# A change to a kernel

A Trainium2 kernel in raw Bass. Each change is traced through the code before it is run; then its result is given, and at the end why.

## The inputs

From the reference program:

~~~python
D_MODEL = 2048
BATCH = 1
SEQ = 256
DEPTH = 2
DEC_BATCH = 8
DEC_SEQ = 4
PAST_LEN = 2048
PAGE_SIZE = 128
EXPAND = 2
D_INNER = EXPAND * D_MODEL
N_AB = (DEPTH + 1) // 2
N_C = DEPTH // 2
CHUNK = 64
EPS = 1e-6
GLA_WIDTH = D_INNER // 2
GLA_HEADS = 4
GLA_DK = GLA_WIDTH // 2 // GLA_HEADS
GLA_DV = GLA_WIDTH // GLA_HEADS
GLA_QK = GLA_HEADS * GLA_DK
GLA_LOWRANK = 16
GLA_GATE_TEMP = 16.0
ML_WIDTH = D_INNER // 2
ML_HEADS = 4
ML_DK = ML_WIDTH // 2 // ML_HEADS
ML_DV = ML_WIDTH // ML_HEADS
ML_QK = ML_HEADS * ML_DK
ML_CONV = 4
AB_SPLITS = (GLA_QK, GLA_QK, GLA_WIDTH, GLA_WIDTH, GLA_LOWRANK,
             ML_QK, ML_QK, ML_WIDTH, ML_WIDTH, ML_WIDTH, ML_HEADS, ML_HEADS)
AB_IN = 2 * GLA_QK + 2 * GLA_WIDTH + GLA_LOWRANK + 2 * ML_QK + 3 * ML_WIDTH + 2 * ML_HEADS
SSD_HEAD_DIM = 64
SSD_HEADS = D_INNER // SSD_HEAD_DIM
SSD_GROUPS = 8
SSD_HPG = SSD_HEADS // SSD_GROUPS
SSD_STATE = 128
SSD_CONV = 4
SSD_CONV_DIM = D_INNER + 2 * SSD_GROUPS * SSD_STATE
~~~

The reference program's inputs, by name, type and shape:

~~~text
x_prompt: float32 [1, 256, 2048]
x_sample: float32 [8, 4, 2048]
state_gla: float32 [1, 8, 4, 256, 512]
state_mlstm_c: float32 [1, 8, 4, 256, 512]
state_mlstm_n: float32 [1, 8, 4, 256]
state_mlstm_m: float32 [1, 8, 4]
state_mlstm_conv: float32 [1, 8, 3, 2048]
state_ssm: float32 [1, 8, 64, 64, 128]
state_ssm_conv: float32 [1, 8, 3, 6144]
norm_ab: float32 [1, 2048]
w_in_ab: float32 [1, 2048, 14360]
gla_w_a2: float32 [1, 16, 1024]
gla_b_a: float32 [1, 1024]
gla_norm: float32 [1, 2048]
mlstm_conv_w: float32 [1, 4, 2048]
mlstm_conv_b: float32 [1, 2048]
mlstm_b_i: float32 [1, 4]
mlstm_b_f: float32 [1, 4]
mlstm_norm: float32 [1, 2048]
w_out_ab: float32 [1, 4096, 2048]
norm_c: float32 [1, 2048]
w_in_c: float32 [1, 2048, 10304]
ssd_conv_w: float32 [1, 4, 6144]
ssd_conv_b: float32 [1, 6144]
ssd_dt_bias: float32 [1, 64]
ssd_a_log: float32 [1, 64]
ssd_d: float32 [1, 64]
ssd_norm: float32 [1, 4096]
w_out_c: float32 [1, 4096, 2048]
final_norm: float32 [2048]
~~~

## The kernel

This version passes the check below. Parts that the changes do not touch are left out, as marked.

~~~python
from contextlib import ExitStack
import concourse.bass as bass
import numpy as np
from concourse import mybir
from concourse.alu_op_type import AluOpType as ALU
F32 = mybir.dt.float32
F32R = mybir.dt.float32r
U32 = mybir.dt.uint32
ACT = mybir.ActivationFunctionType
P = 128
D = 2048
TP, NB, TD = 256, 8, 4
TS = NB * TD
PAIR = 2 * TD
T = TP + TS
S0 = TP
KT = D // P
HD = 4
DK, DV = 256, 512
GW = 256
UK = 4
UNITS = 4
# ... lines 23 to 25 left out
SSD_H, SSD_P, SSD_N, SSD_G = 64, 64, 128, 8
# ... lines 27 to 34 left out
        self.eng, self.sem, self.n = eng, sem, 0
# ... lines 36 to 57 left out
        self.fold = sb("fold", [P, TS])
# ... lines 59 to 68 left out
def load_unit(sp, core, ws, quad, j, src):
    sp.wait_ge(ws["split"], quad * UNITS + (j + 1))
    sp.sem_inc(ws["turns"], 1)
    sp.dma_start(core.w_raw[:, j % RAW], src).then_inc(ws["arrived"][j % RAW], 16)
# ... lines 73 to 109 left out
class NormJob:
    def __init__(self, core, sem, tag, xT, wcol, sq, var, r, tmp, y=None):
        self.core, self.xT, self.wcol, self.y = core, xT, wcol, y
        self.sq, self.var, self.r, self.tmp = sq, var, r, tmp
        self.ready, self.squared, self.scaled, self.high, self.var_ok, self.r0, self.done, self.sq_free, self.total = (
            sem(f"{tag}_{n}") for n in "x_ready squared scaled high variance r_first normed sq_free total".split())
        self.root = sem(f"{tag}_root")
        self.stored = [sem(f"{tag}_x_stored{q}") for q in range(KT // 4)]
    def store(self, sp, dst, q):
        sp.wait_ge(self.ready, 4 * q + 4)
        sp.dma_start(dst[:, 4 * q:4 * q + 4], self.xT[:, 4 * q:4 * q + 4]).then_inc(self.stored[q], 16)
# ... lines 121 to 197 left out
def setup(nc, core, io, scr, ws, gw):
    with ExitStack() as tmp:
        sb = lambda n, s, d=F32: core.sb(n, s, d, tmp)
        sem = lambda n: nc.alloc_semaphore(name="su_" + n)
# ... lines 202 to 214 left out
        rows = lambda ap: ap.rearrange("o (t c) -> (o t) c", c=P)
# ... lines 216 to 223 left out
        def _(sp):
# ... lines 225 to 235 left out
        def _(pool):
# ... lines 237 to 272 left out
            for src, slot, row in plan[6:]:
                pool.dma_start(par[row:row + src.shape[0], slot], src).then_inc(p_in_pool, 16)
            wv = io["w_in_ab"][0].rearrange("(k p) c -> p k c", p=P)
            for c, src, n in ((0, 6144, 16), (32, 14352, 4), (64, 14356, 4)):
                pool.dma_start(gw[0][:, :, c:c + n], wv[:, :, src:src + n]).then_inc(gw_in, 16)
        @block.vector
        def _(dve):
# ... lines 280 to 291 left out
            def masks_and_parameters():
# ... lines 293 to 305 left out
                st.then_wait(dve.tensor_copy(core.fold[:], core.ident[:, 0:TS]))
                for q in range(1, 4):
                    st.then_wait(dve.tensor_tensor(core.fold[:], core.fold[:], core.ident[:, TS * q:TS * q + TS], ALU.add))
# ... lines 309 to 320 left out
        def _(act):
            st = Steps(act, act_s)
            for src, slot, row in plan[:6]:
                act.dma_start(par[row:row + src.shape[0], slot], src).then_inc(p_in, 16)
# ... lines 325 to 332 left out
        def _(pe):
# ... lines 334 to 361 left out
        self.core, self.io, self.out, self.scr, self.g = core, io, out, scr, g
# ... lines 363 to 409 left out
        core, B = self.core, self.core.bank
# ... lines 411 to 432 left out
        core, g, B = self.core, self.g, self.core.bank
# ... lines 434 to 489 left out
UPD = 16
def ab_mixers(nc, core, io, out, scr, g, ws):
    with ExitStack() as tmp:
        sb = lambda n, s, d=F32: core.sb(n, s, d, tmp)
        sem = lambda n: nc.alloc_semaphore(name="ab_" + n)
# ... lines 495 to 500 left out
        state = sb("state", [P, NB, 2, DV])
# ... lines 502 to 508 left out
        v3, k3m = sb("v3", [P, DV], F32R), sb("k3m", [P, 2, DK], F32R)
# ... lines 510 to 519 left out
        dec = sb("decay", [P, 2, NB])
        wn, cw, ncur, acur = sb("norm_w", [P, 4]), sb("conv_w", [P, 4, 5]), sb("n_cur", [P, 2, NB]), sb("a_cur", [P, 3])
        tail = sb("conv_tail", [P, 4, 27])
        names = ("gb_in gb_used proj_free gates_taken qk_used e0 e_exp e_exps e_tanh ml_conv ml_rows_in ml_rows_used tail_rows tail_turned "
                 "tail_copied tail_out att att_done v_turned v_rows k_turned k_rows k_rest den den_read o_psum o_out o_sq rms var_ok r_first "
                 "pstate pstate_out pstate_stored n_psum n_done n_stored upd upd_done o_ready o_stored tanh_o arg dexp states state_rows q_wide "
# ... lines 526 to 532 stand in the diff
        op = OutProj(core, sem, io, scr, ws, False, 0)
        *bufs, _ = rest_buffers(core, "oa", tmp, False, skip)
        gw = sb("out_dt_w", [P, KT, 64])
        cqf = cq[:].rearrange("p m c -> p (m c)")
        op.place([cqf[:, c:c + 2 * T].rearrange("p (m t) -> p m t", t=T) for c in (0, 2 * T)] + [Ek[:], kf[:]], *bufs[:2])
        rest = OutRest(nc, core, sem, io, out, scr, op, gw, *bufs[2:], None)
        block = tmp.enter_context(nc.Block())
        B = core.bank
# ... lines 541 to 547 stand in the diff
            return 6160 + (h * DK, 1024 + h * DK, 2048 + h * DV, 2048 + GW + h * DV, 4096 + h * DV, 4096 + GW + h * DV,
                           6144 + h * DV, 6144 + GW + h * DV)[gr]
        def turns(eng, written_out=False):
            yield (0, 0, 0, None, None, None)
# ... lines 552 to 565 left out
        def load_head(sp, ml, h, q0, first=0):
            for gr in range(first, 8 if ml else 6):
                c0 = source(ml, h, gr)
                for j in range(UNITS):
                    load_unit(sp, core, ws, q0 + gr, j, wv[:, UK * j:UK * j + UK, bass.ds(c0, GW)])
        @block.sync
        def _(sp):
# ... lines 573 to 602 left out
            rest.sync(sp)
        def pool_wait(pool, sm, value):
            pool.wait_ge(sm, value)
            pool.sem_inc(s["pool_w"], 1)
# ... lines 607 to 617 stand in the diff
            pool.dma_start(gb, scr["gcum"][:, bass.ds(h * 2, 2), :]).then_inc(s["gb_in"], 16)
        def load_rows(pool, h):
            if isinstance(h, int) and h == 0:
                pool_wait(pool, s["gb_used"], 4)
            else:
                pool_wait(pool, s["ml_rows_used"], h)
            pool.dma_start(mlb[:], scr["ml_rows"][bass.ds(h, 1), :].partition_broadcast(P)).then_inc(s["ml_rows_in"], 16)
        def scan_dmas(pool, ml, h, H, next_state, next_rows=None):
            if ml:
                pool_wait(pool, s["tail_copied"], h + 1)
                for k, c0 in ((0, 0), (1, 1024)):
                    pool.dma_start(out["mcv_p"][0, 0][:, bass.ds(h * DK + c0, DK)], tailr[0:3, k * DK:(k + 1) * DK]
                                   ).then_inc(s["tail_out"], 16)
                    pool.dma_start(out["mcv_s"][0].rearrange("b t c -> (b t) c")[:, bass.ds(h * DK + c0, DK)],
                                   tailr[3:27, k * DK:(k + 1) * DK]).then_inc(s["tail_out"], 16)
            dst = out["mc_p" if ml else "gla_p"][0, 0]
            pool_wait(pool, s["pstate_out"], H + 1)
            pool.dma_start(dst[bass.ds(h, 1)].rearrange("o (k p) v -> p (o k) v", p=P), pst[:]).then_inc(s["pstate_stored"], 16)
            if ml:
                pool_wait(pool, s["n_done"], h + 1)
                pool.dma_start(out["mn_p"][0, 0][bass.ds(h, 1)], npr).then_inc(s["n_stored"], 16)
                pool.dma_start(out["mn_s"][0].rearrange("b h k -> b (h k)")[:, bass.ds(h * DK, DK)], nout
                               ).then_inc(s["n_stored"], 16)
            pool_wait(pool, s["o_ready"], H + 1)
# ... lines 642 to 660 stand in the diff
            load_rows(pool, 0)
            scan_dmas(pool, 0, 3, 3, (1, 0))
            with pool.Fori(0, 3) as h:
# ... lines 664 to 670 stand in the diff
            pool_wait(pool, s["tail_out"], 64 * 4)
            rest.gpsimd(pool)
        def sample_att(pe, keys, queries):
            for kt in range(2):
                for g in range(4):
                    c = S0 + PAIR * g - 3 * PAIR
                    i = pe.matmul(B[4][TS * g:TS * g + TS, 384:416], keys[:, kt, c:c + TS], queries[:, kt], start=kt == 0, stop=kt == 1)
            return i
        def t_att(pe, ml, h, H):
            pe.wait_ge(s["e0"], H + 1)
            pe.wait_ge(s["upd_done"], H * UPD + 4)
            if not ml:
# ... lines 683 to 685 left out
                for row, n, col, kb, kc, qc in blocks:
                    for kt in range(2):
                        pe.matmul(B[4][row:row + n, col:col + 64], kb[:, kt, kc:kc + n], DD[:, kt, qc:qc + 64],
                                  start=kt == 0, stop=kt == 1)
                sample_att(pe, Ek[:], DD[:, :, G_QI + S0:G_QI + T]).then_inc(s["att"], 1)
            else:
                qv, kv = DD[:, :, 0:T], DD[:, :, T:2 * T]
                for c0, c1, i0, i1, j0 in ((0, 256, 0, 256, 0), (256, 384, 128, 256, 128)):
                    for kt in range(2):
                        pe.matmul(B[4][:, c0:c1], kv[:, kt, j0:j0 + P], qv[:, kt, i0:i1], start=kt == 0, stop=kt == 1)
# ... lines 696 to 705 left out
        def t_krows(pe, ml, h, H):
            pe.wait_ge(s["v_rows"], H + 1)
            for j in range(2):
                for kt in range(2):
                    pe.transpose(B[5][:, (2 * j + kt) * P:(2 * j + kt + 1) * P], kf[:, kt, j * P:(j + 1) * P], core.ident[:])
            for kt in range(2):
                i = pe.transpose(B[6][:, kt * P:(kt + 1) * P], ks4[:, kt], core.ident[:])
            i.then_inc(s["k_turned"], 1)
            pe.wait_ge(s["att_done"], H + 1)
            if ml:
                mm = lambda *a, **k: pe.matmul(*a, skip_group_check=True, **k)
                mm(B[4][:, 0:256], core.ones[:], att[:, 0:256], start=True, stop=False)
                mm(B[4][:, 128:256], core.ones[:], att[:, 256:384], start=False, stop=False)
                mm(B[4][:, S0:T], core.ones[:], att[:, 384:416], start=False, stop=False)
                for kt in range(2):
                    i = mm(B[4][:, S0:T], core.ones[:], qn[:, kt], start=False, stop=kt == 1)
# ... lines 722 to 729 left out
        def t_states(pe, ml, h, H):
            pe.wait_ge(s["q_wide"], H + 1)
            for half in range(2):
                for kt in range(2):
# ... lines 734 to 740 stand in the diff
        def t_pv(pe, ml, h, H):
            pe.wait_ge(s["k_rows"], H + 1)
            if ml:
                pe.wait_ge(s["den_read"], h + 1)
            pe.wait_ge(s["state_rows"], H + 1)
            mm = lambda *a, **k: pe.matmul(*a, skip_group_check=True, **k)
            for f in range(4):
                bk, c = B[4 + f], slice(f * P, (f + 1) * P)
                mm(bk[:, 0:256], vrow[:, 0, c], att[:, 0:256], start=True, stop=False)
                mm(bk[:, 128:256], vrow[:, 1, c], att[:, 256:384], start=False, stop=False)
                mm(bk[:, S0:T], vs[:, c], att[:, 384:416], start=False, stop=False)
                mm(bk[:, S0:T], state_rows(ml)[:, c], core.fold[:], start=False, stop=True).then_inc(s["o_psum"], 1)
        def t_rms(pe, ml, h, H):
            pe.wait_ge(s["o_out"], H * 4 + 4)
            for kt in range(2):
                for j in range(2):
                    i = pe.matmul(B[4 + kt][:, :], krow[:, j, kt * P:(kt + 1) * P], vrow[:, j, :], start=j == 0, stop=j == 1)
            i.then_inc(s["pstate"], 1)
            if ml:
                pe.matmul(B[7][0:1, 0:DK], core.ones[:, 0:1], krow[:, 0, :], start=True, stop=False)
                pe.matmul(B[7][0:1, 0:DK], core.ones[:, 0:1], krow[:, 1, :], start=False, stop=True)
                pe.matmul(B[7][0:NB, DK:2 * DK], core.pseg[:], kfull[:], start=True, stop=True
# ... lines 763 to 781 stand in the diff
        def t_tail(pe, h):
            pe.wait_ge(s["tail_rows"], h + 1)
            pe.wait_ge(s["upd_done"], (h + 4) * UPD + 4)
            for k in range(4):
# ... lines 786 to 793 stand in the diff
                    t_tail(pe, h)
                if i < 4:
                    t_part(pe, i, 1, h, H)
                if i < 2:
                    pe.wait_ge(s["proj_free"], NQ + i + 1)
                else:
                    pe.wait_ge(op.summed, i - 1)
                for j in range(UNITS):
# ... lines 802 to 808 stand in the diff
            for ml, h, q0, sml, sh, H in turns(pe, True):
                if ml is None:
                    t_out(pe, sh, H)
                    continue
                slots = 8 if ml or sml else 6
                for i in range(slots):
                    if ml is not None:
                        pe.wait_ge(s["proj_free"], q0 + i + 1)
                    for j in range(UNITS):
                        if ml is not None:
# ... lines 819 to 828 stand in the diff
                        t_part(pe, i, sml, sh, H)
        def a_evac(act, ml, h, q0, i):
            H = h + (4 if ml else 0)
            act.wait_ge(ws["used"], (q0 + i) * UNITS + 2 * UNITS)
            hz = isinstance(h, int) and h == 0
# ... lines 834 to 860 left out
        def a_part(act, slot, ml, h, H, st):
            if slot == 0:
# ... lines 863 to 866 left out
                act.activation(v3[:], B[7][:, :], ACT.Copy)
# ... lines 868 to 871 left out
                if not (isinstance(H, int) and H == 0):
# ... lines 873 to 880 left out
            if slot == 2:
                if not ml:
                    for f in range(4):
                        act.wait_ge(s["o_psum"], H * 4 + (f + 1))
                        if f == 0 and not (isinstance(H, int) and H == 0):
# ... lines 886 to 891 left out
            if slot == 3:
                act.wait_ge(s["pstate"], H + 1)
                if not (isinstance(H, int) and H == 0):
# ... lines 895 to 911 left out
        def _(act):
            st = Steps(act, s["act"])
            act.sem_inc(s["proj_free"], 2)
            for ml, h, q0, sml, sh, H in turns(act):
                st.restart()
                if ml is None:
                    a_out(act, sh, H, st)
                    continue
                slots = 8 if ml or sml else 6
                for i in range(slots):
                    for j in range(UNITS):
                        if ml is not None:
                            split_hi_unit(act, core, ws, q0 + i + 1, j)
                        if sml is None:
# ... lines 926 to 934 left out
                    if sml is not None and i < (8 if sml else 6):
                        a_part(act, i, sml, sh, H, st)
                if ml == 0:
                    act.wait_ge(s["upd_done"], h * UPD + 4)
                    act.activation(dec[:], samples2(gb[:, :, S0:T])[:, :, :, TD - 1], ACT.Exp, scale=1.0 / 16
# ... lines 940 to 985 left out
        def v_ml_start(dve, h, st):
# ... lines 987 to 996 left out
            st.then_wait(dve.tensor_copy(ncur[:], g["nT"][:, bass.ds(h * 2, 2), :]))
            st.then_wait(dve.tensor_copy(acur[:], g["acol"][:, :, bass.ds(h, 1)].rearrange("p j o -> p (j o)")))
            if not (isinstance(h, int) and h == 0):
# ... lines 1000 to 1015 left out
        def v_ml_args(dve, h):
            dve.wait_ge(s["ml_rows_in"], h * 16 + 16)
            dve.wait_ge(s["o_out"], h * 4 + 16)
            for c0, c1, i0, rows, j in ((0, 256, 0, slice(0, P), 0), (256, 384, 128, slice(0, P), 1), (384, 416, S0, slice(0, P), 2)):
                ins = dve.tensor_scalar(Dm[rows, c0:c1], mlb[rows, R_NM + i0:R_NM + i0 + c1 - c0], acur[rows, j:j + 1], 0.0,
# ... lines 1021 to 1032 left out
        def v_ml_factors(dve, h, st):
# ... lines 1034 to 1038 left out
            for kt in range(2):
                dve.tensor_tensor(samples(qn[:, kt]), samples(qe[:, kt]), ncur[:, kt].unsqueeze(2).broadcast_to([P, NB, TD]), ALU.mult)
# ... lines 1041 to 1045 left out
        def v_tail(dve, h):
            dve.wait_ge(s["tail_turned"], h + 1)
            if not (isinstance(h, int) and h == 0):
                dve.wait_ge(s["tail_out"], h * 64)
            dve.tensor_copy(tailr, B[7][0:27, :]).then_inc(s["tail_copied"], 1)
        def v_part(dve, slot, ml, h, H, st):
            if slot == 0:
# ... lines 1053 to 1055 left out
                else:
# ... lines 1057 to 1060 left out
                    for c, col in enumerate((0, 64, 256, 320)):
                        rows = slice(64 * (c % 2), 64 * (c % 2) + 64)
                        dve.copy_predicated(att[rows, col:col + CH], tri[rows, rows], B[4][rows, col:col + CH])
# ... lines 1064 to 1070 left out
                st.then_wait(dve.tensor_scalar(wn[:], core.parT[:, bass.ds(h * 4 + c0, 4)], 0.5, None, ALU.mult))
            if slot == 1:
# ... lines 1073 to 1076 left out
                dve.tensor_tensor(k3m[:], B[6][:, 0:DK].unsqueeze(1).broadcast_to([P, 2, DK]),
# ... lines 1078 to 1092 left out
            if slot == 3:
# ... lines 1094 to 1100 left out
                if ml:
                    dve.wait_ge(s["n_psum"], h + 1)
                    if not (isinstance(h, int) and h == 0):
                        dve.wait_ge(s["n_stored"], h * 32)
                    dve.tensor_copy(npr, B[7][0:1, 0:DK])
                    dve.scalar_tensor_tensor(nout, g["nrow"][:, bass.ds(h * DK, DK)], g["dcol"][:, bass.ds(h, 1)],
                                             B[7][0:NB, DK:2 * DK], ALU.mult, ALU.add).then_inc(s["n_done"], 1)
                dve.wait_ge(s["r_first"], H + 1)
                st.then_wait(rsqrt_newton(dve, r[:], var[:], t1[:], st))
                for f in range(4):
# ... lines 1111 to 1124 stand in the diff
                op.low_o(dve, c)
            for i in range(OG):
                if i < 4:
                    v_part(dve, i, 1, h, H, st)
                for j in range(UNITS):
# ... lines 1130 to 1136 stand in the diff
            rest.vector(dve)
        @block.vector
        def _(dve):
            st = Steps(dve, s["dve"])
            dve.sem_inc(s["upd_done"], 4)
            dve.memset(att[:], 0.0)
            st.then_wait(dve.memset(cq[:, :, 0:3], 0.0))
            for ml, h, q0, sml, sh, H in turns(dve):
                st.restart()
                if ml is None:
                    v_out(dve, sh, H, st)
                    continue
                if sml is None:
                    g0.vector(dve, None, st)
                for i in range(8 if ml or sml else 6):
                    for j in range(UNITS):
                        if ml is not None:
# ... lines 1154 to 1163 stand in the diff
                            v_gla_factors(dve, h, st)
                        if ml == 0 and (i, j) == (5, 2):
                            v_stacks(dve, ml, h, h, st)
# ... lines 1167 to 1180 left out
                    if sml is not None and i < 4:
                        if i == 0 and sml:
                            v_tail(dve, sh)
                        v_part(dve, i, sml, sh, H, st)
# ... lines 1185 to 1187 left out
                if ml:
                    dve.wait_ge(s["upd_done"], h * UPD + (4 * UPD + 4))
                    st.then_wait(dve.tensor_copy(dec[:], mlb[:, R_DEC:R_N].unsqueeze(1).broadcast_to([P, 2, NB])))
# ... lines 1191 to 1193 left out
OG = D // GW
class OutProj:
    def __init__(self, core, sem, io, scr, ws, last, par0):
        self.core, self.ws, self.last, self.par0 = core, ws, last, par0
# ... lines 1198 to 1208 left out
    def load_weights(self, sp, n, j):
        half, og = (n // OG, n % OG) if isinstance(n, int) else (1, n - OG)
        k = KT * half + UK * j
        load_unit(sp, self.core, self.ws, n + self.q0, j, self.w[:, k:k + UK, bass.ds(og * GW, GW)])
    def chunk(self, c):
        hi, lo = (self.core.xn_hi, self.core.xn_lo) if c < 4 else (self.o2_hi, self.o2_lo)
        k = slice(4 * (c % 4), 4 * (c % 4) + 4)
# ... lines 1216 to 1233 left out
    def project(self, pe, n, j):
        c = self.core
        hi, lo = (c.xn_hi, c.xn_lo) if isinstance(n, int) and n < OG else (self.o2_hi, self.o2_lo)
        if isinstance(n, int) and n % OG == 0:
            pe.wait_ge(self.o_split, j + 4 * (n // OG) + 1)
        par = (n + self.par0) % 2 if isinstance(n, int) else None
# ... lines 1240 to 1247 left out
class OutRest:
    def __init__(self, nc, core, sem, io, out, scr, op, gw, xT, sq, var, r, t1, rows):
        self.nc, self.core, self.io, self.out, self.scr, self.op, self.gw = nc, core, io, out, scr, op, gw
        self.last, self.q0, self.xT, self.sq = op.last, op.q0 + OG, xT, sq
        self.rows = rows
# ... lines 1253 to 1261 left out
    def sync(self, sp):
# ... lines 1263 to 1269 left out
        if self.last:
            for f in range(4):
                for j in range(3):
                    n = 3 * f + j
                    sp.wait_ge(self.y_rows[n % 2], n // 2 + 1)
                    if j < 2:
                        sp.dma_start(out["y_p"][0, j * P:(j + 1) * P, f * 512:(f + 1) * 512], self.rows[:, n % self.RS]
# ... lines 1277 to 1307 left out
        core, norm = self.core, self.norm
        B = core.bank
# ... lines 1310 to 1327 left out
        core = self.core
# ... lines 1329 to 1338 left out
    def raw_rows(self, act, f):
        for j in range(3):
# ... lines 1341 to 1343 left out
            act.activation(self.rows[0:k, n], self.core.bank[5 + j][0:k, :], ACT.Copy).then_inc(self.raw, 1)
# ... lines 1345 to 1349 left out
    def rows_out(self, eng, scaled, n):
        k = P if n % 3 < 2 else TS
        if n < 9:
            eng.wait_ge(self.raw, n + 1)
            src = self.rows[0:k, n]
        else:
            eng.wait_ge(self.turned, n + 1)
            src = self.core.bank[5 + n % 3][0:k, :]
        scaled(self.rows[0:k, n], src, self.norm.r[0:k, 2 * (n % 3):2 * (n % 3) + 1]).then_inc(self.y_rows[n % 2], 1)
    def a_squares(self, act, tiles, n):
        norm = self.norm
        for i in range(2):
# ... lines 1362 to 1365 left out
            act.activation(self.sq[:, slot:slot + 1], self.xT[:, bass.ds(n + i, 1)], ACT.Square).then_inc(norm.squared, 1)
    def scalar(self, act):
        core, ws, q0, norm = self.core, self.op.ws, self.q0, self.norm
# ... lines 1369 to 1406 left out
        core, ws, q0, norm = self.core, self.op.ws, self.q0, self.norm
# ... lines 1408 to 1444 left out
    return o2_hi, o2_lo, xT, sq, var, r, t1, (sb("rows", [P, 12, 512]) if last else None)
# ... lines 1446 to 1450 left out
        self.core, self.io, self.scr, self.g = core, io, scr, g
# ... lines 1452 to 1485 left out
        core, B = self.core, self.core.bank
# ... lines 1487 to 1500 left out
        core, g, B = self.core, self.g, self.core.bank
# ... lines 1502 to 1543 left out
def ssd_mixer(nc, core, io, out, scr, g, ws):
    with ExitStack() as tmp:
        sb = lambda n, s, d=F32: core.sb("ssd_" + n, s, d, tmp)
        sem = lambda n: nc.alloc_semaphore(name="ssd_" + n)
# ... lines 1548 to 1551 left out
        PP = sb("decay", [P, 8, 416])
# ... lines 1553 to 1557 left out
        state, stT = sb("state", [P, NB, 4, SSD_N]), sb("state_turned", [P, 2, 512])
        z = sb("z", [P, 4, T])
        stack, bstack = sb("x_stack", [P, 4, P]), sb("b_stack", [P, 96])
        xw3, xsr = sb("xw3", [96, 512], F32R), sb("x_sample_rows", [P, 512])
# ... lines 1562 to 1569 left out
        irows = spare[:, 1024:1536]
# ... lines 1571 to 1581 left out
        st_in, st_out = [sem(f"state_in{i}") for i in range(2)], [sem(f"state_out{i}") for i in range(2)]
# ... lines 1583 to 1589 left out
        rest = OutRest(nc, core, sem, io, out, scr, op, None, *bufs[2:], rows)
        block = tmp.enter_context(nc.Block())
        B = core.bank
# ... lines 1593 to 1649 left out
        def _(sp):
# ... lines 1651 to 1676 left out
        def pool_wait(pool, sm, value):
            pool.wait_ge(sm, value)
            pool.sem_inc(s["pool_w"], 1)
        rows_of = lambda ap: ap.rearrange("b h p n -> b (h p) n")
        ssm_in, ssm_out = rows_of(io["state_ssm"][0]), rows_of(out["ssm_s"][0])
        def load_state(pool, gg, half):
            for b in range(4 * half, 4 * half + 4):
                pool.dma_start(state[:, b], ssm_in[b, bass.ds(gg * 512, 512), :].rearrange("(q p) n -> p q n", p=P)
                               ).then_inc(st_in[half], 16)
        def store_state(pool, gg, half):
            pool_wait(pool, s["upd"], gg * 8 + (4 * half + 4))
            for b in range(4 * half, 4 * half + 4):
                pool.dma_start(ssm_out[b, bass.ds(gg * 512, 512), :].rearrange("(q p) n -> p q n", p=P), state[:, b]
                               ).then_inc(st_out[half], 16)
        def load_nb(pool, gg):
            pool.dma_start(nb[:], scr["negc"][bass.ds(gg * 8, 8), :].partition_broadcast(P)).then_inc(s["nb_in"], 16)
        def load_we(pool, gg):
            v = scr["we"].rearrange("(a two) t -> two a t", two=2)
            for hh in range(2):
                pool.dma_start(we[64 * hh:64 * hh + 64], v[hh, bass.ds(gg * 4, 4), :].partition_broadcast(64)).then_inc(s["we_in"], 16)
        def store_tails(pool, gg):
            pool_wait(pool, free[0], at("tail_bc", gg - 1)[1] + 1)
            cs = out["scv_s"][0].rearrange("b t c -> (b t) c")
            for o, rows in ((out["scv_p"][0, 0], slice(0, 3)), (cs, slice(3, 27))):
                pool.dma_start(o[:, bass.ds(gg * 512, 512)], tailr[rows, 0:512]).then_inc(s["tail_out"], 16)
                for i in range(2):
                    pool.dma_start(o[:, bass.ds(gg * P + 4096 + 1024 * i, P)], tailr[rows, 512 + P * i:640 + P * i]
                                   ).then_inc(s["tail_out"], 16)
        def pool_scan(pool, G, nxt):
            for half in range(2):
                store_state(pool, G, half)
                if nxt is not None:
                    pool_wait(pool, st_out[half], nxt * 64)
                    load_state(pool, nxt, half)
            if nxt is not None:
                pool_wait(pool, s["we_used"], nxt)
                load_we(pool, nxt)
            pool_wait(pool, s["pst_out"], G + 1)
            pool.dma_start(rows_of(out["ssm_p"][0])[0, bass.ds(G * 512, 512), :].rearrange("(q p) n -> p q n", p=P), pst[:]
                           ).then_inc(s["pst_stored"], 16)
            if nxt is not None:
                store_tails(pool, nxt)
                pool_wait(pool, full[0], at("rms", G)[1] + 1)
                load_nb(pool, nxt)
            pool_wait(pool, s["o_ready"], G + 1)
            pool.dma_start(scr["oT"][:, bass.ds(G * 4, 4)], y[:]).then_inc(s["o_stored"], 16)
        @block.gpsimd
        def _(pool):
# ... lines 1725 to 1727 left out
            load_state(pool, 0, 0)
            load_state(pool, 0, 1)
# ... lines 1730 to 1733 left out
            pool_wait(pool, st_out[0], 64 * NG)
            pool_wait(pool, st_out[1], 64 * NG)
            pool_wait(pool, s["pst_stored"], 16 * NG)
            pool_wait(pool, s["o_stored"], 16 * NG)
            pool_wait(pool, s["tail_out"], 96 * NG)
            rest.gpsimd(pool)
        mm = lambda pe, *a, **k: pe.matmul(*a, skip_group_check=True, **k)
        def t_cb(pe, G):
# ... lines 1742 to 1744 left out
            mm(pe, bk[:, 0:256], bt[:, 0:P], ct[:, 0:TP], start=True, stop=True)
            mm(pe, bk[:, 256:384], bt[:, P:TP], ct[:, P:TP], start=True, stop=True)
            mm(pe, bk[96:128, 384:416], bt[:, S0:T], ct[:, S0:T], start=True, stop=True).then_inc(full_, 1)
# ... lines 1748 to 1768 left out
        def t_state(pe, b, G):
            bk, full_ = fill(f"st{b}")
            wait_free(pe, f"st{b}", G)
            pe.wait_ge(st_in[b // 4], G * 64 + 64)
            for q in range(4):
                i = pe.transpose(bk[:, q * P:(q + 1) * P], state[:, b, q], core.ident[:])
            i.then_inc(full_, 1)
        def t_inter(pe, half, G):
            bk, full_ = fill("inter")
            if half == 0:
                wait_free(pe, "inter", G)
            wait_read(pe, f"st{4 * half + 3}", G)
            for g_ in range(4):
                i = pe.matmul(bk[TS * g_:TS * g_ + TS, :], cwide[:, TS * (4 * half + g_):TS * (4 * half + g_) + TS], turned[g_], start=half == 0, stop=half == 1)
            i.then_inc(full_ if half else s["st_used"], 1)
        def t_update(pe, i, G):
            bk, full_ = fill(f"u{i}")
            wait_free(pe, f"u{i}", G)
            if i == 0:
                wait_read(pe, "brow", G)
            q, half = i % 4, i // 4
            pe.matmul(bk[:, :], xw3[:, q * P:(q + 1) * P], b3m[:, 4 * half:4 * half + 4].rearrange("p b n -> p (b n)"),
                      start=True, stop=True).then_inc(full_, 1)
# ... lines 1792 to 1800 left out
        def t_y(pe, q, G):
# ... lines 1802 to 1807 left out
            halves = [(slice(64 * hh, 64 * hh + 64), 2 * q + hh, slice(128 * q + 64 * hh, 128 * q + 64 * hh + 64)) for hh in range(2)]
            for o, h, c in halves:
                mm(pe, bk[o, 0:256], xdt[:, 0, c], PP[:, h, 0:256], start=True, stop=False)
# ... lines 1811 to 1818 stand in the diff
            bk, full_ = fill(job)
            wait_free(pe, job, gg - 1)
            pe.wait_ge(s["tails"], gg + 1)
            for i, t in enumerate((range(4), range(4, 6))[part]):
# ... lines 1823 to 1829 left out
        T_STEPS = {0: ("x0", "x1"), 1: ("stack", "cb"), 2: ("brow", "st0"), 3: ("st1", "st2"),
                   4: ("st3",), 5: ("u0", "u1", "in0"), 6: ("u2", "u3"), 7: ("st4", "st5"), 8: ("st6",),
                   9: ("st7",), 10: ("u4", "u5", "in1"), 11: ("u6", "u7"), 12: ("y0",), 13: ("pstate", "y1"),
                   14: ("y2",), 15: ("y3",), 18: ("rms",)}
        def t_step(pe, k, G):
            for job in T_STEPS.get(k, ()):
# ... lines 1836 to 1851 left out
                elif job[0] == "u":
                    t_update(pe, int(job[1:]), G)
# ... lines 1854 to 1868 left out
        def _(pe):
# ... lines 1870 to 1891 left out
        def left_over(gg, k):
            return isinstance(gg, int) and gg == NG - 1 and k == 19
# ... lines 1894 to 1907 left out
        def a_step(act, k, G, st):
            if k == 1:
                bk = wait_full(act, "stack", G)
                act.activation(xw3[:], bk[0:96, :], ACT.Copy)
                act.activation(xsr[96:128], bk[96:128, :], ACT.Copy).then_inc(free[at("stack", 0)[0]], 1)
# ... lines 1913 to 1915 left out
            for b in {2: (0,), 3: (1, 2), 4: (3,), 7: (4, 5), 8: (6,), 9: (7,)}.get(k, ()):
# ... lines 1917 to 1925 left out
                for q in range(4):
                    ins = act.activation(state[:, b, q], state[:, b, q], ACT.Copy, scale=we[:, q, e:e + 1])
                if b % 4 == 3:
                    ins.then_inc(s["decayed"], 1)
            if k in (5, 6):
                for q in ((0, 1), (2, 3))[k - 5]:
                    act.wait_ge(s["args"], G * 4 + (q + 1))
                    act.activation(PP[:, 2 * q:2 * q + 2], PP[:, 2 * q:2 * q + 2], ACT.Exp).then_inc(s["exps"], 1)
# ... lines 1934 to 1978 left out
        def _(act):
# ... lines 1980 to 2072 left out
        def v_update(dve, i, G, st):
            q, half = i % 4, i // 4
            bk = wait_full(dve, f"u{i}", G)
            if q == 0:
                dve.wait_ge(s["decayed"], G * 2 + half + 1)
            S = state[:, 4 * half:4 * half + 4, q]
            dve.tensor_tensor(S, S, bk[:].rearrange("p (b n) -> p b n", n=P), ALU.add).then_inc(s["upd"], 1)
            dve.wait_ge(s["upd"], G * 8 + (i + 1))
            dve.sem_inc(free[at(f"u{i}", 0)[0]], 1)
# ... lines 2082 to 2089 left out
        def v_step(dve, k, G, st):
            if k == 0:
                dve.wait_ge(s["gated"], G * 4)
                dve.tensor_copy(cc[:], g["cols"][:, :, bass.ds(G * 8, 8)])
                dve.tensor_scalar(wn[:], core.parT[:, bass.ds(G * 4 + C_SN, 4)], 0.5, None, ALU.mult)
                st.then_wait(dve.tensor_copy(dd[:], core.parT[:, bass.ds(G * 4 + C_D, 4)]))
                v_x(dve, 0, G)
                v_x(dve, 1, G)
            if k == 1:
# ... lines 2099 to 2105 left out
                dve.tensor_tensor(xsr[96:128].rearrange("p (h c) -> p h c", c=64), xsr[96:128].rearrange("p (h c) -> p h c", c=64),
# ... lines 2107 to 2117 left out
            for i in {5: (0, 1), 6: (2, 3), 10: (4, 5), 11: (6, 7)}.get(k, ()):
                v_update(dve, i, G, st)
# ... lines 2120 to 2125 left out
            if k == 11:
                bk = wait_full(dve, "inter", G)
                dve.tensor_tensor(irows.rearrange("p (h c) -> p h c", c=64), bk[:].rearrange("p (h c) -> p h c", c=64),
# ... lines 2129 to 2166 left out
        def _(dve):
# ... lines 2168 to 2171 left out
            for gg, G in turns(dve):
# ... lines 2173 to 2178 left out
                for i in range(SL):
                    for j in range(UNITS):
# ... lines 2181 to 2184 left out
                        if G is None:
                            g1.vector(dve, 4 * i + j, st)
                            if 4 * i + j == 6:
# ... lines 2188 to 2193 stand in the diff
                            v_prep(dve, 4 * i + j, gg, st)
def program(nc, io, out):
    with ExitStack() as ctx:
        ctx.enter_context(nc.allow_non_contiguous_dma(reason="a few columns of gates"))
        core = Core(nc, ctx)
# ... lines 2199 to 2223 left out
def kernel(**inputs):
# ... lines 2225 to 2235 left out
    return tuple(got[f"out_{n}"] for n, _ in _OUTS)
~~~

## The check

Each version is built for the chip and then run in the instruction-level simulator with its race detector on. The run must end, and the outputs must be finite and agree with the reference within bounds. A version can fail by a data race, a semaphore race, a deadlock, NaN or inf, wrong values, a read of memory that it has not written, or a refusal by the build. The simulator fills memory that was never written with NaN and refuses most reads of bytes that still belong to an earlier tile. The race detector takes semaphore waits and drains, with what follows from them, as order. Queue order serves between TensorE's matmuls and transposes, except in the row-tile case below; on another engine it does not order a compute instruction's write after an earlier compute instruction's read, whatever the distance. It also counts as data races, when nothing orders them, two engines on one PSUM bank and 32-partition quadrant, reads included; two matmuls from different row tiles of one tiling mode into one bank and quadrant; and two Pool instructions in which different Q7 cores both read or both write the same 16 partitions, the cores being counted from each operand's start partition. A wait on an engine's compute instruction covers its earlier compute instructions. Most reads of SBUF or PSUM bytes last written under another tensor's name are refused, padding included.

## Change 1, to the kernel above

~~~diff
--- before.py
+++ after.py
@@ -526,7 +526,7 @@
                  "tanh_z sq_sum dve act pool_w").split()
         s = {n: sem(n) for n in names}
         st_in = [sem(f"state_in{b}") for b in range(NB)]
-        st_out = [sem(f"state_out{b}") for b in range(NB)]
+        st_out = [[sem(f"state_out{b}_{kt}") for kt in range(2)] for b in range(NB)]
         tmp.close()
         with ExitStack() as over:
             g0 = Gates0(core, sem, io, out, scr, g, over, ahead, gap)
@@ -541,7 +541,7 @@
         proj_banks = [(B[0], B[1]), (B[2], B[3])]
         wv = io["w_in_ab"][0].rearrange("(k p) c -> p k c", p=P)
         NQ = 4 * 6 + 4 * 8
-        ORDER = tuple(range(0, NB, 2)) + tuple(range(1, NB, 2))
+        SETS = UPD // 4
         def source(ml, h, gr):
             if not ml:
                 return (h * DK, 1024 + h * DK, 2048 + h * DV, 2048 + GW + h * DV, 4096 + h * DV, 4096 + GW + h * DV)[gr]
@@ -607,11 +607,19 @@
         sg_in, sg_out = io["state_gla"][0], out["gla_s"][0]
         sm_in, sm_out = io["state_mlstm_c"][0], out["mc_s"][0]
         tiles_of = lambda ap: ap.rearrange("o (k p) v -> p (o k) v", p=P)
-        def load_state(pool, ml, h, H, b):
-            src = (sm_in if ml else sg_in)[b, bass.ds(h, 1)]
-            if not (isinstance(H, int) and H == 0):
-                pool_wait(pool, st_out[b], H * 16)
-            pool.dma_start(state[:, b], tiles_of(src)).then_inc(st_in[b], 16)
+        def load_states(pool, ml, h, H, n):
+            half, kt = n // 2, n % 2
+            for b in range(half, NB, 2):
+                if not (isinstance(H, int) and H == 0):
+                    pool_wait(pool, st_out[b][kt], H * 16)
+                src = tiles_of((sm_in if ml else sg_in)[b, bass.ds(h, 1)])
+                pool.dma_start(state[:, b, kt], src[:, kt]).then_inc(st_in[b], 16)
+        def store_states(pool, ml, h, H, n):
+            half, kt = n // 2, n % 2
+            for g, b in enumerate(range(half, NB, 2)):
+                pool_wait(pool, s["upd_done"], H * UPD + (4 * n + g + 1 + 4))
+                dst = tiles_of((sm_out if ml else sg_out)[b, bass.ds(h, 1)])
+                pool.dma_start(dst[:, kt], state[:, b, kt]).then_inc(st_out[b][kt], 16)
         def load_gates(pool, h):
             if not (isinstance(h, int) and h == 0):
                 pool_wait(pool, s["gb_used"], h)
@@ -642,19 +650,19 @@
             pool.dma_start(scr["oT"][:, bass.ds(H * 4, 4)], oT[:]).then_inc(s["o_stored"], 16)
             if next_rows is not None:
                 load_rows(pool, next_rows)
-            for b in ORDER:
-                pool_wait(pool, s["upd_done"], H * UPD + (8 * (b % 2) + 4 + b // 2 + 1 + 4))
-                pool.dma_start(tiles_of((sm_out if ml else sg_out)[b, bass.ds(h, 1)]), state[:, b]).then_inc(st_out[b], 16)
+            for n in range(SETS):
+                store_states(pool, ml, h, H, n)
+                if next_state is not None and n > 0:
+                    load_states(pool, *next_state, H + 1, n - 1)
             if next_state is not None:
-                for b in ORDER:
-                    load_state(pool, *next_state, H + 1, b)
+                load_states(pool, *next_state, H + 1, SETS - 1)
         @block.gpsimd
         def _(pool):
             g0.gpsimd(pool)
             load_gates(pool, 0)
             pool_wait(pool, g0.done, 1)
-            for b in range(NB):
-                load_state(pool, 0, 0, 0, b)
+            for n in range(SETS):
+                load_states(pool, 0, 0, 0, n)
             with pool.Fori(0, 3) as h:
                 load_gates(pool, h + 1)
                 scan_dmas(pool, 0, h, h, (0, h + 1))
@@ -664,7 +672,8 @@
                 scan_dmas(pool, 1, h, h + 4, (1, h + 1), h + 1)
             scan_dmas(pool, 1, 3, 7, None)
             for b in range(NB):
-                pool_wait(pool, st_out[b], 16 * 8)
+                for kt in range(2):
+                    pool_wait(pool, st_out[b][kt], 16 * 8)
             pool_wait(pool, s["o_stored"], 16 * 8)
             pool_wait(pool, s["pstate_stored"], 16 * 8)
             pool_wait(pool, s["n_stored"], 32 * 4)
@@ -734,7 +743,7 @@
                     for g in range(4):
                         b = 4 * half + g
                         if kt == 0:
-                            pe.wait_ge(st_in[b], H * 16 + 16)
+                            pe.wait_ge(st_in[b], H * 32 + 32)
                         i = pe.matmul(B[7][TS * g:TS * g + TS, :], q_wide(ml)[:, kt, TS * b:TS * b + TS], state[:, b, kt],
                                       start=half == 0 and kt == 0, stop=half == 1 and kt == 1)
             i.then_inc(s["states"], 1)
@@ -763,19 +772,18 @@
                           ).then_inc(s["n_psum"], 1)
             pe.wait_ge(s["sq_sum"], H + 1)
             pe.matmul(B[6][:, 0:T], core.ones[:], sq[:, 0], start=True, stop=True).then_inc(s["rms"], 1)
-        def t_update(pe, ml, h, H, i0, i1):
-            if i0 == 0:
+        def t_update(pe, ml, h, H, n):
+            if n == 0:
                 pe.wait_ge(s["pstate_out"], H + 1)
                 pe.wait_ge(s["var_ok"], H + 1)
                 if ml:
                     pe.wait_ge(s["n_done"], h + 1)
-            for n in range(-(-i0 // 4), -(-i1 // 4)):
-                half, kt = n // 2, n % 2
-                pe.wait_ge(s["upd_done"], H * UPD + (4 * n + 4))
-                for g in range(4):
-                    rows = slice(TS * g, TS * g + TS)
-                    i = pe.matmul(B[4 + g][:, :], k3m[rows, half, kt * P:(kt + 1) * P], v3[rows, :], start=True, stop=True)
-                i.then_inc(s["upd"], 1)
+            half, kt = n // 2, n % 2
+            pe.wait_ge(s["upd_done"], H * UPD + (4 * n + 4))
+            for g in range(4):
+                rows = slice(TS * g, TS * g + TS)
+                i = pe.matmul(B[4 + g][:, :], k3m[rows, half, kt * P:(kt + 1) * P], v3[rows, :], start=True, stop=True)
+            i.then_inc(s["upd"], 1)
         def t_part(pe, slot, ml, h, H):
             first = (t_att, t_krows, t_pv, t_rms)
             first[slot](pe, ml, h, H)
@@ -786,8 +794,11 @@
                 i = pe.transpose(B[7][0:27, k * P:(k + 1) * P], tail[:, k], core.ident[:])
             i.then_inc(s["tail_turned"], 1)
         def update_at(i, j):
-            t = (i - 3) * UNITS + j - 1
-            return t if 0 <= t < UPD else None
+            return i - 3 if 3 <= i < 3 + SETS and j == 1 else None
+        def update_set(ml, i, j):
+            if ml:
+                return i - 4 if i >= 4 and j == 1 else None
+            return 2 * (i - 4) + j // 2 if 4 <= i < 6 and j % 2 else None
         def t_out(pe, h, H):
             for i in range(OG):
                 if i == 0:
@@ -802,7 +813,7 @@
                     op.project(pe, i, j)
                     u = update_at(i, j)
                     if u is not None:
-                        t_update(pe, 1, h, H, u, u + 1)
+                        t_update(pe, 1, h, H, u)
             rest.tensor(pe)
         @block.tensor
         def _(pe):
@@ -819,10 +830,9 @@
                             project_unit(pe, core, ws, q0 + i, j, core.xn_hi, core.xn_lo, 0, proj_banks[i % 2], True, True)
                         if sml is None:
                             g0.tensor(pe, (i, j))
-                        if sml is not None and 4 <= i < (8 if sml else 6):
-                            n = UPD // ((4 if sml else 2) * UNITS)
-                            u0 = ((i - 4) * UNITS + j) * n
-                            t_update(pe, sml, sh, H, u0, u0 + n)
+                        u = update_set(sml, i, j) if sml is not None else None
+                        if u is not None:
+                            t_update(pe, sml, sh, H, u)
                     if sml is not None and i < 4:
                         if i == 0 and sml:
                             t_tail(pe, sh)
@@ -1111,14 +1121,13 @@
                     ins = dve.scalar_tensor_tensor(oT[:, f], oT[:, f], wn[:, f:f + 1], r[:], ALU.mult, ALU.mult)
                 st.then_wait(ins)
                 dve.tensor_tensor(oT[:], oT[:], tz, ALU.mult).then_inc(s["o_ready"], 1)
-        def v_update(dve, H, i0, i1):
-            for n in range(-(-i0 // 4), -(-i1 // 4)):
-                half, kt = n // 2, n % 2
-                dve.wait_ge(s["upd"], H * (UPD // 4) + (n + 1))
-                for g in range(4):
-                    b = 2 * g + half
-                    dve.scalar_tensor_tensor(state[:, b, kt], state[:, b, kt], dec[:, kt, b:b + 1], B[4 + g][:, :],
-                                             ALU.mult, ALU.add).then_inc(s["upd_done"], 1)
+        def v_update(dve, H, n):
+            half, kt = n // 2, n % 2
+            dve.wait_ge(s["upd"], H * SETS + (n + 1))
+            for g in range(4):
+                b = 2 * g + half
+                dve.scalar_tensor_tensor(state[:, b, kt], state[:, b, kt], dec[:, kt, b:b + 1], B[4 + g][:, :],
+                                         ALU.mult, ALU.add).then_inc(s["upd_done"], 1)
         def v_out(dve, h, H, st):
             v_tail(dve, h)
             for c in range(4):
@@ -1130,7 +1139,7 @@
                     split_lo_unit(dve, core, ws, NQ + i + 1, j)
                     u = update_at(i, j)
                     if u is not None:
-                        v_update(dve, H, u, u + 1)
+                        v_update(dve, H, u)
                     if i == OG - 1:
                         op.low_o(dve, 4 + j)
                 op.add_half(dve, i)
@@ -1154,10 +1163,9 @@
                             split_lo_unit(dve, core, ws, q0 + i + 1, j)
                         if sml is None:
                             g0.vector(dve, (i, j), st)
-                        if sml is not None and 4 <= i < (8 if sml else 6):
-                            n = UPD // ((4 if sml else 2) * UNITS)
-                            u0 = ((i - 4) * UNITS + j) * n
-                            v_update(dve, H, u0, u0 + n)
+                        u = update_set(sml, i, j) if sml is not None else None
+                        if u is not None:
+                            v_update(dve, H, u)
                         if ml == 0 and (i, j) == (4, 1):
                             v_gla_differences(dve, h)
                         if ml == 0 and (i, j) == (5, 1):
@@ -1811,8 +1819,9 @@
             for o, h, c in halves:
                 mm(pe, bk[o, 128:256], xdt[:, 1, c], PP[:, h, 256:384], start=False, stop=True)
             for o, h, c in halves:
-                mm(pe, bk[o, S0:T], xsr[96:128, c], PP[96:128, h, 384:416], start=True, stop=False)
-            i = mm(pe, bk[:, S0:T], irows[:, q * P:(q + 1) * P], core.fold[:], start=False, stop=True)
+                mm(pe, bk[o, S0:T], xsr[:, c], PP[:, h, 384:416], start=True, stop=False)
+            for o, h, c in halves:
+                i = mm(pe, bk[o, S0:T], irows[:, c], core.fold[:], start=False, stop=True)
             i.then_inc(full_, 1)
         def t_tail(pe, part, gg):
             job = ("tail_x", "tail_bc")[part]
@@ -2188,6 +2197,7 @@
                                 dve.wait_ge(g1.done, 1)
                                 dve.memset(cbm[0:96, 384:416], 0.0)
                                 dve.memset(PP[0:96, :, 384:416], 0.0)
+                                dve.memset(xsr[0:96], 0.0)
                         if G is not None and i + j > 0 and not left_over(gg, 4 * i + j):
                             v_step(dve, 4 * i + j, G, st)
                         if gg is not None:
~~~

### Trace

1. Hunks in order.
- `st_out` becomes 8x2 semaphores. `ORDER` goes, and `SETS = 16 // 4 = 4` arrives.
- `load_states` and `store_states` move `state[:, b, kt]` by set `n`, with `half, kt = n // 2, n % 2`.
- `scan_dmas` interleaves stores and loads. The first loads go by set. The closing waits cover each `kt`.
- `t_states` waits `st_in[b]` at `H * 32 + 32`.
- `t_update` and `v_update` take a set number. `update_at` returns a set, and `update_set` is new (banks B[4..7], `upd`, `upd_done`).
- SSD `t_y` reads all of `xsr` and `PP[:, h, 384:416]`, and splits the `irows` matmul into two 64-column parts.
- One `memset(xsr[0:96])` is added.

2. Shapes of the new DMAs. `tiles_of` gives [128, 2, 512], so `src[:, kt]` is [128, 512]. `state[:, b, kt]` is [128, 512], also F32. Partitions come from dim 0 and the last dim is contiguous, so the operands are legal.

3. Which update frees which store? Set n, index g is update number 4n+g+1, on `b = 2 * g + half`. `store_states` enumerates `range(half, NB, 2)`, so g=0 gives b=half and g=3 gives b=6+half, the same mapping. The wait is `H * UPD + (4 * n + g + 1 + 4)`, where the 4 is the initial `dve.sem_inc(s["upd_done"], 4)`. At H=0, n=0, g=0 it is 5, the first DVE increment. At n=3, g=3 it is 20. At H=7, n=3, g=3 it is 112+20=132, the last update. Each store follows its own write.

4. Can the next load overwrite bytes still being stored? For n=1 the pool stores set 1, then calls `load_states(..., H + 1, 0)`, which waits `st_out[b][kt]` at (H+1)*16. Each (b, kt) is stored once per head, so this is the full count of the stores up to H. Set 3 is loaded after the loop. The semaphore is private to one (b, kt), and the next store cannot be issued until the load and its update are done, so no two stores share the count in flight.

5. Can a load of H+1 hit a read of H by PE? `t_states` reads `state` before `t_update` in PE's queue. The DVE update waits `upd`, which covers earlier PE instructions, and the pool waits `upd_done`. That chain closes it. While set n-1 loads, DVE may be updating set n, but those are other bytes (a different kt or a different b parity).

6. Two loads share `st_in[b]`. Partial increments can mix, which is the hazard the Trainium skill describes for DMAs sharing a semaphore. Here the wait is for 32 per head at `kt == 0`, the sum of both full increments: 32 at H=0, 160 at H=4, 256 at H=7. The H+1 load starts only after PE has passed the H wait, through `upd` and `upd_done`. Only the two intended DMAs can meet the value. The wait covers kt=1 as well.

7. Does the pool order deadlock? Store set n needs only DVE updates of head H. Load set n-1 needs a store already issued. Updates of H need no load of H+1. The closing waits are 16*8=128 per (b, kt), and eight stores give 128.

8. Update positions in the output turn. The old t = (i-3)*4+j-1 ran a set only at t=0, 4, 8, 12, hence (3,1), (4,1), (5,1), (6,1). The new `update_at` gives the same four, with `OG` = 8.

9. Update positions in the main loop. Old ML sets ran at (4..7, 0), now at (4..7, 1). Old GLA sets ran at (4,0), (4,2), (5,0), (5,2), now at (4,1), (4,3), (5,1), (5,3). Each of the four sets occurs once. With `sml` = 0 and eight slots, `i < 6` stops extras. PE and DVE call the same function at the same place.

10. Does the shift stall anything? PE at (4,3) waits for `H * UPD + 8`, met by DVE's set 0 at (4,1). PE at (5,3) waits +16, met by DVE at (5,1). Set 0 still waits `pstate_out`, `var_ok` and `n_done`. B[4..7] see nothing else printed in slots 4 to 7. `t_att` and `t_tail` of the next turn wait for the previous head's full count. ACT's `dec` rewrite and DVE's wait `upd_done` for that count after their slot loops.

11. What changes neighbours on DVE? `v_stacks` at (5,2) formerly followed set 3 and now precedes it. `v_gla_differences` and `v_gla_factors` still follow the update of their slot. If `v_stacks` overwrote `k3m`, `v3` or `dec`, or waited on the last `upd_done`, there would be a race or a hang. The printed writers are `a_part` slot 0 for `v3`, `v_part` slot 1 for `k3m`, and the ends of turns for `dec`. The body of `v_stacks` and the ML placements are left out, so a small risk stays.

12. `pool_w` now rises more often. No printed line waits on it. Eight more semaphores are allocated against the 256 on the core, of which some are reserved. The 52 names and the lists make 76 in this block, but the total over all blocks cannot be formed.

13. SSD: who writes `xsr[0:96]`? The added memset does, after `g1.done`, beside the existing memset of `PP[0:96, :, 384:416]`. Group writes touch only `xsr[96:128]`, so the zeros persist. The memset precedes every group's DVE steps, and PE's read in `t_y` follows later DVE work, some of whose waits are in omitted lines.

14. Does `PP[0:96, h, 384:416]` stay finite? ACT applies `Exp` to whole `PP[:, 2 * q:2 * q + 2]`, so 0 becomes 1. Repeated over eight groups without a reset it would reach inf, and inf times the zero of `xsr` is NaN. `cbm[0:96, 384:416]` is also zeroed, which makes sense only for a product over all partitions. That product returns the block to 0 each group. The product line is left out, but the memset points to it.

15. Accumulation in `t_y`. For each half, `start=True` on `bk[o, S0:T]` clears the bank's bits only in that half's two quadrants. Columns 0:256 are already final and keep their data. The `irows[:, c]` matmul then adds with bits set. c = 128q+64hh lands on partitions 64hh, the same elements as the former whole matmul. K is 128 throughout, so there is one row tile, and the two column tiles use disjoint quadrants. `xsr`, `PP`, `irows` and `fold` keep legal shapes, with N=32. The increment is on the last matmul, and matmuls complete in order.

16. Weighing. No fault is found in the printed lines. The riskiest new access is PE's read of `PP[0:96, h, 384:416]` against `xsr[0:96]`, closed by the two zeroed blocks together with the `cbm` zeros. Next comes the early reload of `state[:, b, kt]`, closed by `pool_wait(pool, st_out[b][kt], H * 16)`. What remains is the unseen `v_stacks`, the unseen `PP` product and the semaphore total. The forecast is a pass.

Verdict before the run: it passes the check (chance of passing: 83 in 100).

### Result

The version passed the check. It also gave the right result on a Trainium2 chip.

## Why change 1 passed

A near version failed with a semaphore race:

~~~text
SemaphoreRace: Pool (I-1647) waits for semaphore $168 ab_state_out0 >= 16, which can be met by Pool (I-1578) (incremented it to 16) and also by Pool (I-1614) (incremented it to 32): on hardware the wait may pass after either.
~~~

From that version to this one:

~~~diff
--- before.py
+++ after.py
@@ -527,5 +527,5 @@
         s = {n: sem(n) for n in names}
         st_in = [sem(f"state_in{b}") for b in range(NB)]
-        st_out = [sem(f"state_out{b}") for b in range(NB)]
+        st_out = [[sem(f"state_out{b}_{kt}") for kt in range(2)] for b in range(NB)]
         tmp.close()
         with ExitStack() as over:
@@ -612,5 +612,5 @@
             for b in range(half, NB, 2):
                 if not (isinstance(H, int) and H == 0):
-                    pool_wait(pool, st_out[b], H * 32 + (16 * kt - 16))
+                    pool_wait(pool, st_out[b][kt], H * 16)
                 src = tiles_of((sm_in if ml else sg_in)[b, bass.ds(h, 1)])
                 pool.dma_start(state[:, b, kt], src[:, kt]).then_inc(st_in[b], 16)
@@ -620,5 +620,5 @@
                 pool_wait(pool, s["upd_done"], H * UPD + (4 * n + g + 1 + 4))
                 dst = tiles_of((sm_out if ml else sg_out)[b, bass.ds(h, 1)])
-                pool.dma_start(dst[:, kt], state[:, b, kt]).then_inc(st_out[b], 16)
+                pool.dma_start(dst[:, kt], state[:, b, kt]).then_inc(st_out[b][kt], 16)
         def load_gates(pool, h):
             if not (isinstance(h, int) and h == 0):
@@ -673,5 +673,6 @@
             scan_dmas(pool, 1, 3, 7, None)
             for b in range(NB):
-                pool_wait(pool, st_out[b], 32 * 8)
+                for kt in range(2):
+                    pool_wait(pool, st_out[b][kt], 16 * 8)
             pool_wait(pool, s["o_stored"], 16 * 8)
             pool_wait(pool, s["pstate_stored"], 16 * 8)
~~~

The easiest place to break is the early reload. `scan_dmas` now issues store sets 0 and 1 of a head, then loads set 0 of the next head into bytes that store set 0 may still be reading. `pool_wait(pool, st_out[b][kt], H * 16)` keeps it right: each semaphore counts the stores of one (b, kt). For the load with H=1 only one store has incremented it, so 16 has one meaning. The following store of that half waits for `upd_done` of the next head, which needs the reload first.

The near version had one `st_out[b]` and waited for `H * 32 + (16 * kt - 16)`. For b=0, H=1, kt=0 that is 16. By then the stores of kt=0 and kt=1 had both been issued, and either could bring the count to 16. The message shows this: a wait for `ab_state_out0 >= 16`, with Pool increments to 16 and to 32. The two instructions are likely the set 0 and set 1 stores.

The deciding rule comes from the message and from the Trainium skill's page on DMA: two DMAs in flight on one semaphore can fill each other's count, and queue order gives no completion order. The passing `st_in[b]` is also shared by two DMAs, but PE waits for `H * 32 + 32`, the sum of both, before it reads either half.

The trace in hindsight. The forecast was right. Step 4 decided it: each (b, kt) has its own count, and no two stores on one count are in flight together. Step 6 closed the related doubt about `st_in[b]` with 32, 160 and 256, which recount correctly.

Step 5 is false in "DVE may be updating set n": `store_states` for set n has already waited for all four of its updates before load set n-1 is issued, so DVE can be at set n+1.

Steps 11, 12 and 14 rested on left-out lines (`v_stacks`, the semaphore total, the product over `PP`). The pass settles the semaphore total for the build and shows no failure from the other two; the correct result on the chip agrees.

To carry over. When one DMA is split into halves and one half's completion is awaited while the other half's DMA may be in flight, check that the awaited count can be met only by the intended half. A shared semaphore is sound there only for the sum of both, unless the other half's increment is ordered after the wait or after the increments that the wait counts.
